# A change to a kernel

A Trainium2 kernel in Tile. Each change is traced through the code before it is run; then its result is given, and at the end why.

## The inputs

From the reference program:

~~~python
D_MODEL = 2048
BATCH = 1
SEQ = 256
DEPTH = 1
MIX_WIDTH = D_MODEL
HG_WIDTH = MIX_WIDTH // 2
DA_WIDTH = MIX_WIDTH - HG_WIDTH
HG_HEADS = 8
HG_DK = HG_WIDTH // HG_HEADS
HG_DV = HG_WIDTH // HG_HEADS
HG_CHUNK = 64
DA_HEADS = 8
DA_DV = DA_WIDTH // DA_HEADS
DA_DH = DA_DV // 2
Q_BLOCK = 128
D_FF = -(-8 * D_MODEL // (3 * 256)) * 256
EPS = 1e-6
LB_FLOOR = 1e-30
LB_CEIL = 1.0 - 1e-6
SPLIT_WIDTHS = [HG_WIDTH] * 5 + [DA_WIDTH] * 3
W_IN_COLS = sum(SPLIT_WIDTHS)
kernel_name = 'hybrid_hgrn2_diffattn_encoder'
_drawn_inputs = setup_inputs
def setup_inputs(seed: int = 0) -> dict:
    key = jax.random.key(seed)
    ks = jax.random.split(key, 16)
    f32 = jnp.float32
    def nrm(k, shape, scale):
        return jax.random.normal(k, shape, dtype=f32) * scale
    return {
        'x': nrm(ks[0], (BATCH, SEQ, D_MODEL), 1.0),
        'norm_mix_w': 1.0 + nrm(ks[1], (DEPTH, D_MODEL), 0.02),
        'w_in': nrm(ks[2], (DEPTH, D_MODEL, W_IN_COLS), D_MODEL ** -0.5),
        'hg_lb_logits': 1.0 + nrm(ks[3], (2, DEPTH, HG_WIDTH), 0.1),
        'hg_onorm_w': 1.0 + nrm(ks[4], (DEPTH, HG_DV), 0.02),
        'da_qnorm_w': 1.0 + nrm(ks[5], (DEPTH, DA_DH), 0.02),
        'da_knorm_w': 1.0 + nrm(ks[6], (DEPTH, DA_DH), 0.02),
        'da_lambda': nrm(ks[7], (DEPTH, 4, DA_DH), 0.1),
        'da_subln_w': 1.0 + nrm(ks[8], (DEPTH, DA_DV), 0.02),
        'w_out': nrm(ks[9], (DEPTH, MIX_WIDTH, D_MODEL), MIX_WIDTH ** -0.5),
        'norm_ffn_w': 1.0 + nrm(ks[10], (DEPTH, D_MODEL), 0.02),
        'w_gate': nrm(ks[11], (DEPTH, D_MODEL, D_FF), D_MODEL ** -0.5),
        'w_up': nrm(ks[12], (DEPTH, D_MODEL, D_FF), D_MODEL ** -0.5),
        'w_down': nrm(ks[13], (DEPTH, D_FF, D_MODEL), D_FF ** -0.5),
    }
def setup_inputs(seed=0):
    import zlib
    import numpy as np
    out = dict(_drawn_inputs(seed))
    spreads = {}
    factors = {'hg_onorm_w': 7.329,
     'da_qnorm_w': 5.378,
     'da_knorm_w': 5.414,
     'da_subln_w': 5.376,
     'norm_ffn_w': 4.564}
    for name, (base, spread) in spreads.items():
        noise = np.random.default_rng([zlib.crc32(name.encode()), seed]).standard_normal(out[name].shape)
        drawn = base * np.exp(spread * noise) if base else spread * noise
        out[name] = __import__('jax').numpy.asarray(drawn.astype(out[name].dtype))
    for name, factor in factors.items():
        out[name] = (out[name] * factor).astype(out[name].dtype)
    return out
~~~

## The kernel

This version passes the check below.

~~~python
import math
from collections import deque
from contextlib import ExitStack
import numpy as np
import concourse.bass as bass
import concourse.tile as tile
from concourse import mybir
from concourse.masks import make_identity
from concourse._compat import with_exitstack
F32 = mybir.dt.float32
F32R = mybir.dt.float32r
BF16 = mybir.dt.bfloat16
U8 = mybir.dt.uint8
AF = mybir.ActivationFunctionType
ALU = mybir.AluOpType
AX = mybir.AxisListType
PSUM = bass.MemoryType.PSUM
P = 128
SEQ = 256
TT = SEQ // P
NC = 512
HPC = NC // P
KG = 4
DH = 64
EPS = 1e-6
WARMUP, X_AT = 13, 4
X_CUTS = [2, 2]
KU = 2
RAW_BUFS, HL_BUFS, HAT_BUFS = 5, 3, 5
EVERY_IN, EVERY_OUT, EVERY_FFN, WIDTH = 1, 1, 2, 2
LB_FLOOR = 1e-30
LB_CEIL = 1.0 - 1e-6
LEVELS = [1, 2, 4, 8, 16, 32, 64]
LAM_INIT = 0.8 - 0.6 * math.exp(-0.3 * 0)
def sub_ap(t, off, dims):
    a = t[:] if not isinstance(t, bass.AP) else t
    return bass.AP(a.tensor, a.offset + off, [list(a.ap[0])] + [list(d) for d in dims])
@with_exitstack
def encoder_layer(ctx: ExitStack, tc: tile.TileContext, xT, xr, w_in, w_out, w_gate, w_up, w_down,
                  nmix_w, params,
                  dist, masks, out):
    nc = tc.nc
    NK = xT.shape[1]
    D = NK * P
    NCH_IN = w_in.shape[0]
    G = NCH_IN // 8
    NH = G * HPC
    NCH_D = w_out.shape[0]
    NF = w_gate.shape[0]
    NKF = NF * HPC
    NKG = NK // KG
    DEPTH = (params.shape[1] - NK - 4 - 4 * DH) // (2 * NH)
    const = ctx.enter_context(tc.tile_pool(name="const", bufs=1))
    wpool = ctx.enter_context(tc.tile_pool(name="wpool", bufs=4))
    big = ctx.enter_context(tc.tile_pool(name="big", bufs=1))
    small = ctx.enter_context(tc.tile_pool(name="small", bufs=4))
    mixctx = ctx.enter_context(ExitStack())
    mixp = mixctx.enter_context(tc.tile_pool(name="mixp", bufs=1))
    work = mixctx.enter_context(tc.tile_pool(name="work", bufs=2))
    ps_mm = ctx.enter_context(tc.tile_pool(name="ps_mm", bufs=3, space=PSUM))
    ps_tp = ctx.enter_context(tc.tile_pool(name="ps_tp", bufs=2, space=PSUM))
    ps_sc = ctx.enter_context(tc.tile_pool(name="ps_sc", bufs=3, space=PSUM))
    class Stream:
        def __init__(self, srcs):
            self.srcs, self.raw, self.parts = srcs, {}, {}
            self.nl = self.ns = self.at = 0
        def cuts(self, u):
            return [slice(k, k + 1) for k in range(KU)] if u == 0 else [slice(0, KU)]
        def load(self, upto):
            while self.nl <= min(upto, len(self.srcs) - 1):
                raw = wpool.tile([P, KU, NC], F32, tag="raw", name="raw", bufs=RAW_BUFS)
                for k in self.cuts(self.nl):
                    self.last_load = nc.sync.dma_start(out=raw[:, k, :], in_=self.srcs[self.nl][:, k, :])
                self.raw[self.nl] = raw
                self.nl += 1
        def split(self, upto):
            self.load(upto)
            while self.ns <= min(upto, len(self.srcs) - 1):
                raw = self.raw.pop(self.ns)
                hi = wpool.tile([P, KU, NC], F32R, tag="whi", name="whi", bufs=HL_BUFS)
                lo = wpool.tile([P, KU, NC], F32R, tag="wlo", name="wlo", bufs=HL_BUFS)
                for k in self.cuts(self.ns):
                    nc.scalar.copy(out=hi[:, k, :], in_=raw[:, k, :])
                    self.last_split = nc.vector.tensor_tensor(out=lo[:, k, :], in0=raw[:, k, :],
                                                              in1=hi[:, k, :].bitcast(F32), op=ALU.subtract)
                self.parts[self.ns] = (hi, lo)
                self.ns += 1
        def next(self):
            u = self.at
            self.at += 1
            self.load(u + HL_BUFS - 2 + RAW_BUFS)
            self.split(u + HL_BUFS - 2)
            return self.parts.pop(u)
    def halves(src):
        return [src[:, i * KU:(i + 1) * KU, :] for i in range(KG // KU)]
    nmw = const.tile([P, NK], F32, name="nmw")
    nc.scalar.dma_start(out=nmw, in_=nmix_w)
    h_hi = big.tile([P, NK, SEQ], F32R, tag="hhi", name="h_hi")
    h_lo = big.tile([P, NK, SEQ], F32R, tag="hlo", name="h_lo")
    xsb = big.tile([P, TT, D], F32, tag="x", name="xsb")
    order = []
    for g in range(G):
        order += [(1, g), (2, g), (0, g), (3, g), (4, g), (5, g), (6, g), (7, g)]
    KO1 = list(range(0, 2 * NH - HPC))
    KO2 = list(range(2 * NH - HPC, 2 * NH))
    srcs = []
    for kind, g in order:
        for kg in range(NKG):
            srcs += halves(w_in[kind * G + g, kg])
    for c in range(NCH_D):
        for kg in range(len(KO1) // KG):
            srcs += halves(w_out[c, kg])
    for c in range(NCH_D):
        srcs += halves(w_out[c, len(KO1) // KG])
    for f in range(NF):
        for w in (w_gate, w_up):
            for kg in range(NKG):
                srcs += halves(w[f, kg])
    for c in range(NCH_D):
        for kg in range(NKF // KG):
            srcs += halves(w_down[c, kg])
    stream = Stream(srcs)
    warm = const.tile([P, NC], BF16, name="warm")
    nc.vector.memset(warm, 0.0)
    wps = ps_tp.tile([P, NC], F32, tag="tp", name="wps")
    for _ in range(WARMUP):
        nc.tensor.matmul(out=wps, lhsT=warm[:, :P], rhs=warm, start=True, stop=True)
    def split_x(xt, k0, n):
        for k in range(n):
            kk = k0 + k
            nc.scalar.activation(out=h_hi[:, kk, :], in_=xt[:, kk % KG, :], func=AF.Copy, scale=nmw[:, kk:kk + 1])
            nc.vector.scalar_tensor_tensor(out=h_lo[:, kk, :], in0=xt[:, kk % KG, :], scalar=nmw[:, kk:kk + 1],
                                           in1=h_hi[:, kk, :].bitcast(F32), op0=ALU.mult, op1=ALU.subtract)
    k0 = 0
    for n in X_CUTS + [KG] * (NKG - 1):
        if k0 % KG == 0:
            xt = work.tile([P, KG, SEQ], F32, tag="zs", name="xt", bufs=2)
        nc.sync.dma_start(out=xt[:, k0 % KG:k0 % KG + n, :], in_=xT[:, k0:k0 + n, :])
        k0 += n
        upto = min(-(-k0 // KU) - 1, RAW_BUFS - 1)
        stream.load(upto)
        split_x(xt, k0 - n, n)
        if upto < HL_BUFS:
            stream.split(upto)
    ident = const.tile([P, P], F32, name="ident")
    make_identity(nc, ident)
    nhalf = const.tile([P, 8], F32, name="nhalf")
    nc.gpsimd.memset(nhalf, -0.5)
    dist_sb = const.tile([P, TT, SEQ], F32, name="dist_sb")
    masks_sb = const.tile([P, len(LEVELS), P], U8, name="masks_sb")
    vec = const.tile([P, params.shape[1]], F32, name="vec")
    nfw = vec[:, 0:NK]
    onw, qnw, kn1, slw = (vec[:, NK + i:NK + i + 1] for i in range(4))
    nlb = 2 * NH * DEPTH
    lbx = vec[:, NK + 4:NK + 4 + nlb].rearrange("p (a h l) -> p a h l", a=2, l=DEPTH)
    lq4 = vec[:, NK + 4 + nlb:].rearrange("p (a b d) -> p a b d", a=2, b=2)
    knw = const.tile([P, 2], F32, name="knw")
    lprod = const.tile([P, 2, DH], F32, name="lprod")
    lsum = const.tile([P, 2], F32, name="lsum")
    lexp = const.tile([P, 2], F32, name="lexp")
    lamv = const.tile([P, TT, 2], F32, name="lamv")
    lbm = const.tile([P, 2, NH], F32, name="lbm")
    lb = const.tile([P, 2, NH], F32, name="lb")
    lbf = const.tile([P, 2, NH], F32, name="lbf")
    oml = const.tile([P, 2, NH], F32, name="oml")
    lbd = const.tile([P, 2, NH], F32, name="lbd")
    ssq1 = const.tile([P, TT, NCH_D], F32, name="ssq1")
    rstd1 = const.tile([P, TT], F32, name="rstd1")
    def rsqrt_mean(ss, n, cols, name):
        v = small.tile([P, cols], F32, tag=f"v{cols}", name=name + "_v")
        nc.vector.tensor_scalar(out=v, in0=ss, scalar1=1.0 / n, scalar2=EPS, op0=ALU.mult, op1=ALU.add)
        r = small.tile([P, cols], F32, tag=f"r{cols}", name=name)
        nc.gpsimd.tensor_tensor(out=r, in0=v, in1=nhalf[:, :cols], op=ALU.pow)
        return r
    def token_rstd(ssq, r):
        tot = small.tile([P, TT], F32, tag="tot", name="tot")
        nc.vector.tensor_reduce(out=tot, in_=ssq, axis=AX.X, op=ALU.add)
        nc.vector.tensor_scalar(out=tot, in0=tot, scalar1=1.0 / D, scalar2=EPS, op0=ALU.mult, op1=ALU.add)
        nc.gpsimd.tensor_tensor(out=r, in0=tot, in1=nhalf[:, :TT], op=ALU.pow)
    def later(out, in_):
        with tc.issue_after(stream.last_load.ins):
            nc.sync.dma_start(out=out, in_=in_)
    def setup():
        for _ in range(X_AT):
            yield
        for c in range(NCH_D):
            cs = slice(c * NC, (c + 1) * NC)
            later(xsb[:, :, cs], xr[:, :, cs])
            for tt in range(TT):
                junk = work.tile([P, NC], F32, tag="junk", name="junk", bufs=1)
                nc.scalar.activation(out=junk, in_=xsb[:, tt, cs], func=AF.Square, accum_out=ssq1[:, tt, c:c + 1])
            yield
            yield
        token_rstd(ssq1, rstd1)
        yield
        later(vec, params)
        later(dist_sb, dist)
        yield
        masks_f = work.tile([P, len(LEVELS), P], F32, tag="pk", name="masks_f")
        later(masks_f, masks)
        nc.gpsimd.tensor_copy(out=masks_sb, in_=masks_f)
        yield
        nc.vector.memset(knw, 0.0)
        for m in range(2):
            nc.vector.tensor_copy(out=knw[m * DH:(m + 1) * DH, m:m + 1], in_=kn1[m * DH:(m + 1) * DH, :])
        nc.vector.tensor_scalar(out=qnw, in0=qnw, scalar1=DH ** -0.5, scalar2=None, op0=ALU.mult)
        nc.vector.tensor_scalar(out=slw, in0=slw, scalar1=1.0 - LAM_INIT, scalar2=None, op0=ALU.mult)
        nc.vector.tensor_tensor(out=lprod, in0=lq4[:, :, 0, :], in1=lq4[:, :, 1, :], op=ALU.mult)
        nc.vector.tensor_reduce(out=lsum, in_=lprod, axis=AX.X, op=ALU.add)
        nc.scalar.activation(out=lexp, in_=lsum, func=AF.Exp)
        nc.vector.memset(lamv, 1.0)
        for tt in range(TT):
            nc.vector.tensor_tensor(out=lamv[:, tt, 1:2], in0=lexp[:, 1:2], in1=lexp[:, 0:1], op=ALU.subtract)
            nc.vector.tensor_scalar(out=lamv[:, tt, 1:2], in0=lamv[:, tt, 1:2], scalar1=LAM_INIT, scalar2=None,
                                    op0=ALU.subtract)
        yield
        over_depth = lbm.unsqueeze(3).broadcast_to([P, 2, NH, DEPTH])
        nc.vector.tensor_reduce(out=lbm, in_=lbx, axis=AX.X, op=ALU.max)
        nc.vector.tensor_tensor(out=lbx, in0=lbx, in1=over_depth, op=ALU.subtract)
        nc.scalar.activation(out=lbx, in_=lbx, func=AF.Exp)
        nc.vector.tensor_reduce(out=lbm, in_=lbx, axis=AX.X, op=ALU.add)
        nc.vector.reciprocal(out=lbm, in_=lbm)
        nc.vector.tensor_tensor(out=lbx, in0=lbx, in1=over_depth, op=ALU.mult)
        nc.vector.tensor_tensor(out=lb, in0=lbx[:, :, :, 0], in1=lbx[:, :, :, 0], op=ALU.subtract)
        nc.vector.tensor_scalar(out=lb, in0=lb, scalar1=0.0, scalar2=LB_CEIL, op0=ALU.max, op1=ALU.min)
        nc.vector.tensor_scalar(out=lbf, in0=lb, scalar1=LB_FLOOR, scalar2=None, op0=ALU.max)
        nc.vector.tensor_scalar(out=oml, in0=lb, scalar1=-1.0, scalar2=1.0, op0=ALU.mult, op1=ALU.add)
        nc.vector.tensor_tensor(out=lbd, in0=lb, in1=lbf, op=ALU.subtract)
        yield
    side = deque([setup()])
    turn = [0]
    def pump():
        while side:
            i = turn[0] % min(WIDTH, len(side))
            turn[0] = i + 1
            try:
                next(side[i])
                return
            except StopIteration:
                del side[i]
                turn[0] = i
    def drain():
        while side:
            pump()
    def product(a_hi, a_lo, ks, accs, every):
        nu = len(ks) // KU
        slot = 0
        for i in range(nu):
            whi, wlo = stream.next()
            for tt in range(TT):
                acc = accs[tt]
                for k in range(KU):
                    kk = ks[i * KU + k]
                    hi = a_hi[:, kk, tt * P:(tt + 1) * P]
                    lo = a_lo[:, kk, tt * P:(tt + 1) * P]
                    first = i == 0 and k == 0
                    last = i == nu - 1 and k == KU - 1
                    nc.tensor.matmul(out=acc, lhsT=hi, rhs=whi[:, k, :], start=first, stop=False)
                    nc.tensor.matmul(out=acc, lhsT=hi, rhs=wlo[:, k, :], start=False, stop=False)
                    nc.tensor.matmul(out=acc, lhsT=lo, rhs=whi[:, k, :], start=False, stop=last)
                    slot += 1
                    if every and slot % every == 0:
                        pump()
    def new_accs(other=False):
        pool, tag = (ps_sc, "sc") if other else (ps_mm, "mm")
        return [pool.tile([P, NC], F32, tag=tag, name="acc") for _ in range(TT)]
    m_hi = mixp.tile([P, 2 * NH, SEQ], F32R, name="m_hi")
    m_lo = mixp.tile([P, 2 * NH, SEQ], F32R, name="m_lo")
    Q = 32
    def squares(dst, src):
        for qb in range(P // Q):
            for qa in range(P // Q):
                s = src[Q * qa:Q * qa + Q, :, :].rearrange("p t (k c) -> p t k c", c=P)[:, :, :, Q * qb:Q * qb + Q]
                d = dst[Q * qb:Q * qb + Q, :, :].rearrange("p k (t c) -> p t k c", c=P)[:, :, :, Q * qa:Q * qa + Q]
                with tc.issue_after(stream.last_split.ins):
                    nc.vector.transpose(out=d, in_=s)
                yield
    def put_mixed(src, head, w):
        tp = ps_tp.tile([P, NC], F32, tag="tp", name="tpo")
        for tt in range(TT):
            nc.tensor.transpose(out=tp[:, tt * P:(tt + 1) * P], in_=src[:, tt, :], identity=ident)
        nc.scalar.activation(out=m_hi[:, head, :], in_=tp[:, :SEQ], func=AF.Copy, scale=w)
        nc.vector.scalar_tensor_tensor(out=m_lo[:, head, :], in0=tp[:, :SEQ], scalar=w,
                                       in1=m_hi[:, head, :].bitcast(F32), op0=ALU.mult, op1=ALU.subtract)
    def gla_head(g, hl):
        while not all((kind, g) in kept for kind in (0, 1, 2)):
            yield
        zf, zb, zq = kept[1, g], kept[2, g], kept[0, g]
        head = g * HPC + hl
        cs = slice(hl * P, (hl + 1) * P)
        pk = work.tile([P, 4, SEQ], F32, tag="pk", name="pk")
        tt6 = work.tile([P, 6, SEQ], F32, tag="six", name="t6")
        t1 = tt6[:, 0:3, :]
        t2 = tt6[:, 3:6, :]
        ks = work.tile([P, SEQ], F32, tag="ks", name="ks")
        st = work.tile([P, TT, SEQ], F32, tag="st", name="st")
        for d, z in enumerate((zf, zb)):
            nc.scalar.activation(out=t1[:, d, :], in_=z[:, hl, :], func=AF.Sigmoid)
            nc.scalar.activation(out=pk[:, 2 + d, :], in_=z[:, hl, :], func=AF.Sigmoid, scale=-1.0)
        q = zq[:, hl, :]
        yield
        for d in range(2):
            nc.scalar.activation(out=t1[:, d, :], in_=t1[:, d, :], func=AF.Identity, scale=oml[:, d, head:head + 1],
                                 bias=lbf[:, d, head:head + 1])
            nc.scalar.activation(out=pk[:, 2 + d, :], in_=pk[:, 2 + d, :], func=AF.Identity,
                                 scale=oml[:, d, head:head + 1], bias=lbd[:, d, head:head + 1])
        nc.gpsimd.tensor_copy(out=t1[:, 2, :], in_=t1[:, 0, :])
        yield
        nc.vector.tensor_tensor(out=ks, in0=pk[:, 2, :], in1=pk[:, 3, :], op=ALU.add)
        nc.vector.tensor_tensor(out=pk[:, 0:2, :], in0=q.unsqueeze(1).broadcast_to([P, 2, SEQ]),
                                in1=t1[:, 1:3, :], op=ALU.mult)
        yield
        stf = st.rearrange("p j t -> p (j t)")
        sdiag = sub_ap(st, 0, [[SEQ + P, TT], [1, P]])
        tot = {"t": t1, "base": 0, "n": SEQ, "next": 0}
        def operands(m):
            hat = work.tile([P, 2, SEQ], F32, tag="hat", name="hat", bufs=HAT_BUFS)
            nb = SEQ // (2 * m)
            nc.scalar.copy(out=sub_ap(hat, 0, [[SEQ, 2], [2 * m, nb], [m, 2], [1, m]]),
                           in_=sub_ap(pk, 0, [[2 * SEQ, 2], [2 * m, nb], [SEQ + m, 2], [1, m]]))
            tcur, tbase, tn = tot["t"], tot["base"], tot["n"]
            for base, tb in ((2 * SEQ, 0), (0, tn)):
                ap = sub_ap(pk, base, [[2 * m, nb], [SEQ + m, 2], [1, m]])
                tap = sub_ap(tcur, tbase + tb + 1, [[2, nb], [tn - 1, 2], [0, m]])
                nc.vector.tensor_tensor(out=ap, in0=ap, in1=tap, op=ALU.mult)
            if m < LEVELS[-1]:
                nc.vector.tensor_tensor(out=sub_ap(t2, tot["next"], [[tn // 2, 3], [1, tn // 2]]),
                                        in0=sub_ap(tcur, tbase, [[tn, 3], [2, tn // 2]]),
                                        in1=sub_ap(tcur, tbase + 1, [[tn, 3], [2, tn // 2]]), op=ALU.mult)
                tot.update(t=t2, base=tot["next"], n=tn // 2)
                tot["next"] += 3 * (tn // 2)
            return hat
        def scores(sc, kk, qq):
            for j in range(TT):
                js = slice(j * P, (j + 1) * P)
                nc.tensor.matmul(out=sc[:, j, :], lhsT=kk[:, js], rhs=qq[:, js], start=True, stop=True)
        def put(li, sc):
            nc.vector.copy_predicated(sdiag, masks_sb[:, li, :].unsqueeze(1).broadcast_to([P, TT, P]), sc)
        for pair in ((None, 0), (1, 2), (3, 4), (5, 6)):
            hats = [None if li is None else operands(LEVELS[li]) for li in pair]
            yield
            sc = ps_sc.tile([P, 2, TT, P], F32, tag="sc", name="sc")
            for i, hat in enumerate(hats):
                if hat is None:
                    scores(sc[:, i, :, :], ks, q)
                else:
                    scores(sc[:, i, :, :], hat[:, 1, :], hat[:, 0, :])
            yield
            for i, li in enumerate(pair):
                if li is None:
                    nc.scalar.copy(out=sdiag, in_=sc[:, i, :, :])
                else:
                    put(li, sc[:, i, :, :])
            yield
        sc = ps_sc.tile([P, TT, P], F32, tag="sc", name="sc")
        nc.tensor.matmul(out=sc[:, 0, :], lhsT=pk[:, 2, 0:P], rhs=pk[:, 1, P:2 * P], start=True, stop=True)
        nc.tensor.matmul(out=sc[:, 1, :], lhsT=pk[:, 3, P:2 * P], rhs=pk[:, 0, 0:P], start=True, stop=True)
        nc.scalar.copy(out=stf[:, P:3 * P], in_=sc.rearrange("p j t -> p (j t)"))
        yield
        while (3, g) not in kept:
            yield
        v = kept[3, g]
        o = ps_sc.tile([P, TT, P], F32, tag="sc", name="og")
        for tt in range(TT):
            for j in range(TT):
                nc.tensor.matmul(out=o[:, tt, :], lhsT=st[:, j, tt * P:(tt + 1) * P], rhs=v[:, j, cs],
                                 start=j == 0, stop=j == TT - 1)
        yield
        ss = small.tile([P, TT], F32, tag="ss", name="ss")
        osb = work.tile([P, TT, P], F32, tag="osb", name="osb")
        for tt in range(TT):
            nc.scalar.activation(out=osb[:, tt, :], in_=o[:, tt, :], func=AF.Square, accum_out=ss[:, tt:tt + 1])
        r = rsqrt_mean(ss, P, TT, "rgla")
        yield
        while (4, g) not in kept:
            yield
        sg = kept[4, g]
        for tt in range(TT):
            nc.vector.scalar_tensor_tensor(out=osb[:, tt, :], in0=o[:, tt, :], scalar=r[:, tt:tt + 1],
                                           in1=sg[:, tt, cs], op0=ALU.mult, op1=ALU.mult)
        yield
        put_mixed(osb, head, onw[:, 0:1])
        yield
    def att_head(g, hl):
        while not all((kind, g) in kept for kind in (5, 6)):
            yield
        qn, kn = kept[5, g], kept[6, g]
        head = g * HPC + hl
        cs = slice(hl * P, (hl + 1) * P)
        qk = work.tile([P, 6, SEQ], F32R, tag="six", name="qk")
        zs = (qn[:, hl, :], kn[:, hl, :])
        ops = [(0, 1, 0, qnw[:, 0:1]), (2, 4, 1, knw[:, 0:1]), (3, 5, 1, knw[:, 1:2])]
        for hi, lo, i, w in ops:
            nc.scalar.activation(out=qk[:, hi, :], in_=zs[i], func=AF.Copy, scale=w)
        for hi, lo, i, w in ops:
            nc.vector.scalar_tensor_tensor(out=qk[:, lo, :], in0=zs[i], scalar=w,
                                           in1=qk[:, hi, :].bitcast(F32), op0=ALU.mult, op1=ALU.subtract)
        yield
        st = work.tile([P, TT, SEQ], F32, tag="st", name="at")
        sums = small.tile([P, TT, 2], F32, tag="sums", name="sums")
        pr = work.tile([P, TT, 2, SEQ], F32, tag="pk", name="pr")
        for tt in range(TT):
            sc = ps_sc.tile([P, 2, SEQ], F32, tag="sc", name="sca")
            tsl = slice(tt * P, (tt + 1) * P)
            nc.tensor.matmul(out=sc, lhsT=qk[:, 0, tsl], rhs=qk[:, 2:4, :], start=True, stop=False)
            nc.tensor.matmul(out=sc, lhsT=qk[:, 0, tsl], rhs=qk[:, 4:6, :], start=False, stop=False)
            nc.tensor.matmul(out=sc, lhsT=qk[:, 1, tsl], rhs=qk[:, 2:4, :], start=False, stop=True)
            yield
            nc.vector.scalar_tensor_tensor(out=pr[:, tt, :, :],
                                           in0=dist_sb[:, tt, :].unsqueeze(1).broadcast_to([P, 2, SEQ]),
                                           scalar=-(2.0 ** (-8.0 * (head + 1) / NH)), in1=sc,
                                           op0=ALU.mult, op1=ALU.add)
            nmax = small.tile([P, 2], F32, tag="nmax", name="nmax")
            nc.vector.tensor_reduce(out=nmax, in_=pr[:, tt, :, :], axis=AX.X, op=ALU.max, negate=True)
            for m in range(2):
                nc.scalar.activation(out=pr[:, tt, m, :], in_=pr[:, tt, m, :], func=AF.Exp, bias=nmax[:, m:m + 1],
                                     accum_out=sums[:, tt, m:m + 1])
            yield
        rr = small.tile([P, TT, 2], F32, tag="rr", name="rr")
        nc.vector.reciprocal(out=rr, in_=sums)
        nc.vector.tensor_tensor(out=rr, in0=rr, in1=lamv, op=ALU.mult)
        yield
        for tt in range(TT):
            p = pr[:, tt, :, :]
            nc.scalar.activation(out=p[:, 1, :], in_=p[:, 1, :], func=AF.Copy, scale=rr[:, tt, 1:2])
            nc.vector.scalar_tensor_tensor(out=p[:, 0, :], in0=p[:, 0, :], scalar=rr[:, tt, 0:1], in1=p[:, 1, :],
                                           op0=ALU.mult, op1=ALU.add)
            tpa = ps_tp.tile([P, TT, P], F32, tag="tp", name="tpa")
            for j in range(TT):
                nc.tensor.transpose(out=tpa[:, j, :], in_=p[:, 0, j * P:(j + 1) * P], identity=ident)
            nc.scalar.copy(out=st[:, :, tt * P:(tt + 1) * P], in_=tpa)
            yield
        while (7, g) not in kept:
            yield
        v = kept[7, g]
        o = ps_sc.tile([P, TT, P], F32, tag="sc", name="oa")
        for tt in range(TT):
            for j in range(TT):
                nc.tensor.matmul(out=o[:, tt, :], lhsT=st[:, j, tt * P:(tt + 1) * P], rhs=v[:, j, cs],
                                 start=j == 0, stop=j == TT - 1)
        yield
        ss = small.tile([P, TT], F32, tag="ss", name="ssa")
        osb = work.tile([P, TT, P], F32, tag="osb", name="osba")
        for tt in range(TT):
            nc.scalar.activation(out=osb[:, tt, :], in_=o[:, tt, :], func=AF.Square, accum_out=ss[:, tt:tt + 1])
        r = rsqrt_mean(ss, P, TT, "ratt")
        yield
        for tt in range(TT):
            nc.scalar.activation(out=osb[:, tt, :], in_=o[:, tt, :], func=AF.Copy, scale=r[:, tt:tt + 1])
        yield
        put_mixed(osb, NH + head, slw[:, 0:1])
        yield
    kept = {}
    def evac_in(kind, g, accs):
        if kind in (0, 1, 2, 5, 6):
            t = work.tile([P, TT, NC], F32, tag="zs", name=f"z{kind}", bufs=2)
        elif kind in (3, 7):
            t = work.tile([P, TT, NC], F32, tag="v", name="v")
        else:
            t = work.tile([P, TT, NC], F32, tag="sg", name="sg", bufs=1)
        for tt in range(TT):
            rs = rstd1[:, tt:tt + 1]
            if kind == 4:
                nc.scalar.activation(out=t[:, tt, :], in_=accs[tt], func=AF.Sigmoid, scale=rs)
                nc.vector.scalar_tensor_tensor(out=t[:, tt, :], in0=accs[tt], scalar=rs, in1=t[:, tt, :],
                                               op0=ALU.mult, op1=ALU.mult)
            else:
                nc.scalar.activation(out=t[:, tt, :], in_=accs[tt], func=AF.Copy, scale=rs)
        if kind in (5, 6):
            for tt in range(TT):
                sq = work.tile([P, NC], F32, tag="junk", name="sq", bufs=1)
                nc.scalar.activation(out=sq, in_=t[:, tt, :], func=AF.Square)
                ss = small.tile([P, 8], F32, tag="ss8", name="ss8")
                nc.vector.tensor_reduce(out=ss, in_=sq.rearrange("p (h d) -> p h d", d=DH), axis=AX.X, op=ALU.add)
                r = rsqrt_mean(ss, DH, 8, "rqk")
                tv = t[:, tt, :].rearrange("p (h d) -> p h d", d=DH)
                nc.vector.tensor_tensor(out=tv, in0=tv, in1=r.unsqueeze(2).broadcast_to([P, 8, DH]), op=ALU.mult)
        if kind in (0, 1, 2, 5, 6):
            side.append(turned(kind, g, t))
        else:
            kept[(kind, g)] = t
    def turned(kind, g, t):
        zt = work.tile([P, HPC, SEQ], F32, tag="zt", name=f"zt{kind}", bufs=3)
        yield from squares(zt, t)
        kept[(kind, g)] = zt
    for kind, g in order:
        accs = new_accs()
        product(h_hi, h_lo, list(range(NK)), accs, EVERY_IN)
        evac_in(kind, g, accs)
        if kind == 0:
            side.extend(gla_head(g, hl) for hl in range(HPC))
        if kind == 6:
            side.extend(att_head(g, hl) for hl in range(HPC))
    while len(side) > HPC:
        pump()
    for c in range(NCH_D):
        accs = new_accs()
        product(m_hi, m_lo, KO1, accs, EVERY_OUT)
        for tt in range(TT):
            xs = xsb[:, tt, c * NC:(c + 1) * NC]
            nc.vector.tensor_tensor(out=xs, in0=accs[tt], in1=xs, op=ALU.add)
    drain()
    h2_hi = big.tile([P, NK, SEQ], F32R, tag="hhi", name="h2_hi")
    h2_lo = big.tile([P, NK, SEQ], F32R, tag="hlo", name="h2_lo")
    ssq2 = const.tile([P, TT, NCH_D], F32, name="ssq2")
    for c in range(NCH_D):
        accs = new_accs()
        product(m_hi, m_lo, KO2, accs, 0)
        for tt in range(TT):
            xs = xsb[:, tt, c * NC:(c + 1) * NC]
            nc.vector.tensor_tensor(out=xs, in0=accs[tt], in1=xs, op=ALU.add)
            junk = work.tile([P, NC], F32, tag="junk", name="junk2", bufs=1)
            nc.scalar.activation(out=junk, in_=xs, func=AF.Square, accum_out=ssq2[:, tt, c:c + 1])
        for k2 in range(HPC // 2):
            tp = ps_tp.tile([P, 2, SEQ], F32, tag="tp", name="tpx")
            for k1 in range(2):
                kk = c * HPC + k2 * 2 + k1
                for tt in range(TT):
                    nc.tensor.transpose(out=tp[:, k1, tt * P:(tt + 1) * P], in_=xsb[:, tt, kk * P:(kk + 1) * P],
                                        identity=ident)
            for k1 in range(2):
                kk = c * HPC + k2 * 2 + k1
                nc.scalar.activation(out=h2_hi[:, kk, :], in_=tp[:, k1, :], func=AF.Copy, scale=nfw[:, kk:kk + 1])
                nc.vector.scalar_tensor_tensor(out=h2_lo[:, kk, :], in0=tp[:, k1, :], scalar=nfw[:, kk:kk + 1],
                                               in1=h2_hi[:, kk, :].bitcast(F32), op0=ALU.mult, op1=ALU.subtract)
    rstd2 = const.tile([P, TT], F32, name="rstd2")
    token_rstd(ssq2, rstd2)
    mixctx.close()
    ffn = ctx.enter_context(tc.tile_pool(name="ffn", bufs=2))
    u_hi = ffn.tile([P, NKF, SEQ], F32R, name="u_hi", bufs=1)
    u_lo = ffn.tile([P, NKF, SEQ], F32R, name="u_lo", bufs=1)
    def put_u(f, u):
        ut = ffn.tile([P, HPC, SEQ], F32, tag="ut", name="ut")
        yield from squares(ut, u)
        for k2 in range(HPC // 2):
            us = ut[:, k2 * 2:k2 * 2 + 2, :]
            ksl = slice(f * HPC + k2 * 2, f * HPC + k2 * 2 + 2)
            nc.scalar.copy(out=u_hi[:, ksl, :], in_=us)
            nc.vector.tensor_tensor(out=u_lo[:, ksl, :], in0=us, in1=u_hi[:, ksl, :].bitcast(F32), op=ALU.subtract)
            yield
    for f in range(NF):
        accs = new_accs()
        product(h2_hi, h2_lo, list(range(NK)), accs, EVERY_FFN)
        u = ffn.tile([P, TT, NC], F32, tag="u", name="u")
        for tt in range(TT):
            nc.scalar.activation(out=u[:, tt, :], in_=accs[tt], func=AF.Silu, scale=rstd2[:, tt:tt + 1])
        accs = new_accs(other=True)
        product(h2_hi, h2_lo, list(range(NK)), accs, EVERY_FFN)
        for tt in range(TT):
            nc.vector.scalar_tensor_tensor(out=u[:, tt, :], in0=accs[tt], scalar=rstd2[:, tt:tt + 1],
                                           in1=u[:, tt, :], op0=ALU.mult, op1=ALU.mult)
        side.append(put_u(f, u))
    for c in range(NCH_D):
        accs = new_accs(other=c % 2 == 0)
        product(u_hi, u_lo, list(range(NKF)), accs, EVERY_FFN if c == 0 else 0)
        for tt in range(TT):
            xs = xsb[:, tt, c * NC:(c + 1) * NC]
            nc.vector.tensor_tensor(out=xs, in0=accs[tt], in1=xs, op=ALU.add)
            nc.sync.dma_start(out=out[tt * P:(tt + 1) * P, c * NC:(c + 1) * NC], in_=xs)
def _pieces(w):
    k, n = w.shape
    return w.reshape(k // (KG * P), KG, P, n // NC, NC).transpose(3, 0, 2, 1, 4)
def _layout(i):
    d = i["x"].shape[-1]
    nk = d // P
    x = i["x"].reshape(SEQ, d)
    nh = i["hg_lb_logits"].shape[-1] // P
    dep = i["hg_lb_logits"].shape[1]
    t = np.arange(SEQ)
    dist = np.abs(t[:, None] - t[None, :]).astype(np.float32)
    s = np.arange(P)
    masks = np.zeros((P, len(LEVELS), P), np.float32)
    for li, m in enumerate(LEVELS):
        masks[:, li, :] = (s[:, None] // (2 * m) == s[None, :] // (2 * m)) & (s[:, None] // m != s[None, :] // m)
    col = lambda a, r: np.tile(a.reshape(-1), r).reshape(P, 1)
    return {
        "xT": x.T.reshape(nk, P, SEQ).transpose(1, 0, 2),
        "xr": x.reshape(TT, P, d).transpose(1, 0, 2),
        "w_in": _pieces(i["w_in"][0]),
        "w_out": _pieces(i["w_out"][0]),
        "w_gate": _pieces(i["w_gate"][0]),
        "w_up": _pieces(i["w_up"][0]),
        "w_down": _pieces(i["w_down"][0]),
        "nmix_w": i["norm_mix_w"].reshape(nk, P).T,
        "params": np.concatenate([
            i["norm_ffn_w"].reshape(nk, P).T,
            col(i["hg_onorm_w"], 1), col(i["da_qnorm_w"], 2), col(i["da_knorm_w"], 2), col(i["da_subln_w"], 1),
            i["hg_lb_logits"].reshape(2, dep, nh, P).transpose(3, 0, 2, 1).reshape(P, 2 * nh * dep),
            np.broadcast_to(i["da_lambda"].reshape(1, 4 * DH), (P, 4 * DH))], axis=1),
        "dist": dist.reshape(TT, P, SEQ).transpose(1, 0, 2),
        "masks": masks,
    }
def kernel(**inputs):
    import concourse.bacc as _bacc
    from concourse.bass_utils import run_bass_kernel_spmd as _run
    arrays = {k: np.asarray(v) for k, v in inputs.items()}
    d = arrays["x"].shape[-1]
    arrays = {f"in_{k}": np.ascontiguousarray(v) for k, v in _layout(arrays).items()}
    nc = _bacc.Bacc("TRN2", target_bir_lowering=False, num_devices=1)
    args = [nc.dram_tensor(k, a.shape, mybir.dt.from_np(a.dtype), kind="ExternalInput").ap()
            for k, a in arrays.items()]
    args.append(nc.dram_tensor("out", (SEQ, d), F32, kind="ExternalOutput").ap())
    with tile.TileContext(nc, schedule_with_timeline_sim=True) as tc:
        encoder_layer(tc, *args)
    r = _run(nc, [arrays], core_ids=[0])
    return np.asarray(r.results[0]["out"]).reshape(1, SEQ, d)
~~~

## The check

Each version is built for the chip and then run in the instruction-level simulator with its race detector on. The run must end, and the outputs must be finite and agree with the reference within bounds. A version can fail by a data race, a semaphore race, a deadlock, NaN or inf, wrong values, a read of memory that it has not written, or a refusal by the build. The simulator fills memory that was never written with NaN and refuses most reads of bytes that still belong to an earlier tile. Tile gives a tile its slot at its first write; tiles of one tag take their slots in the order in which the code first writes them, while other ready work may be reordered; a deadlock over slots is found when the kernel is built.

## Change 1, to the kernel above

~~~diff
--- before.py
+++ after.py
@@ -154,7 +154,6 @@
     nlb = 2 * NH * DEPTH
     lbx = vec[:, NK + 4:NK + 4 + nlb].rearrange("p (a h l) -> p a h l", a=2, l=DEPTH)
     lq4 = vec[:, NK + 4 + nlb:].rearrange("p (a b d) -> p a b d", a=2, b=2)
-    knw = const.tile([P, 2], F32, name="knw")
     lprod = const.tile([P, 2, DH], F32, name="lprod")
     lsum = const.tile([P, 2], F32, name="lsum")
     lexp = const.tile([P, 2], F32, name="lexp")
@@ -200,9 +199,6 @@
         later(masks_f, masks)
         nc.gpsimd.tensor_copy(out=masks_sb, in_=masks_f)
         yield
-        nc.vector.memset(knw, 0.0)
-        for m in range(2):
-            nc.vector.tensor_copy(out=knw[m * DH:(m + 1) * DH, m:m + 1], in_=kn1[m * DH:(m + 1) * DH, :])
         nc.vector.tensor_scalar(out=qnw, in0=qnw, scalar1=DH ** -0.5, scalar2=None, op0=ALU.mult)
         nc.vector.tensor_scalar(out=slw, in0=slw, scalar1=1.0 - LAM_INIT, scalar2=None, op0=ALU.mult)
         nc.vector.tensor_tensor(out=lprod, in0=lq4[:, :, 0, :], in1=lq4[:, :, 1, :], op=ALU.mult)
@@ -388,13 +384,17 @@
         head = g * HPC + hl
         cs = slice(hl * P, (hl + 1) * P)
         qk = work.tile([P, 6, SEQ], F32R, tag="six", name="qk")
-        zs = (qn[:, hl, :], kn[:, hl, :])
-        ops = [(0, 1, 0, qnw[:, 0:1]), (2, 4, 1, knw[:, 0:1]), (3, 5, 1, knw[:, 1:2])]
-        for hi, lo, i, w in ops:
-            nc.scalar.activation(out=qk[:, hi, :], in_=zs[i], func=AF.Copy, scale=w)
-        for hi, lo, i, w in ops:
-            nc.vector.scalar_tensor_tensor(out=qk[:, lo, :], in0=zs[i], scalar=w,
-                                           in1=qk[:, hi, :].bitcast(F32), op0=ALU.mult, op1=ALU.subtract)
+        q, k = qn[:, hl, :], kn[:, hl, :]
+        halves_of = [(slice(0, DH), slice(DH, P)), (slice(DH, P), slice(0, DH))]
+        for m, (own, other) in enumerate(halves_of):
+            nc.scalar.activation(out=qk[own, m, :], in_=q[own, :], func=AF.Copy, scale=qnw[own, :])
+            nc.scalar.activation(out=qk[own, 2 + m, :], in_=k[own, :], func=AF.Copy, scale=kn1[own, :])
+            nc.scalar.activation(out=qk[other, 2 + m, :], in_=k[own, :], func=AF.Copy, scale=kn1[own, :])
+        for m, (own, other) in enumerate(halves_of):
+            nc.vector.scalar_tensor_tensor(out=qk[other, m, :], in0=q[own, :], scalar=qnw[own, :],
+                                           in1=qk[own, m, :].bitcast(F32), op0=ALU.mult, op1=ALU.subtract)
+            nc.vector.scalar_tensor_tensor(out=qk[own, 4, :], in0=k[own, :], scalar=kn1[own, :],
+                                           in1=qk[own, 2 + m, :].bitcast(F32), op0=ALU.mult, op1=ALU.subtract)
         yield
         st = work.tile([P, TT, SEQ], F32, tag="st", name="at")
         sums = small.tile([P, TT, 2], F32, tag="sums", name="sums")
@@ -402,9 +402,9 @@
         for tt in range(TT):
             sc = ps_sc.tile([P, 2, SEQ], F32, tag="sc", name="sca")
             tsl = slice(tt * P, (tt + 1) * P)
-            nc.tensor.matmul(out=sc, lhsT=qk[:, 0, tsl], rhs=qk[:, 2:4, :], start=True, stop=False)
-            nc.tensor.matmul(out=sc, lhsT=qk[:, 0, tsl], rhs=qk[:, 4:6, :], start=False, stop=False)
-            nc.tensor.matmul(out=sc, lhsT=qk[:, 1, tsl], rhs=qk[:, 2:4, :], start=False, stop=True)
+            for m, (own, _) in enumerate(halves_of):
+                nc.tensor.matmul(out=sc[:, m, :], lhsT=qk[:, m, tsl], rhs=qk[:, 2 + m, :], start=True, stop=False)
+                nc.tensor.matmul(out=sc[:, m, :], lhsT=qk[own, m, tsl], rhs=qk[own, 4, :], start=False, stop=True)
             yield
             nc.vector.scalar_tensor_tensor(out=pr[:, tt, :, :],
                                            in0=dist_sb[:, tt, :].unsqueeze(1).broadcast_to([P, 2, SEQ]),
~~~

### Trace

1. The hunks, in order.
- Hunk 1 removes the const tile `knw` [128, 2].
- Hunk 2 removes the memset of `knw` and the two copies from `kn1` on VectorE in `setup`.
- Hunk 3 rewrites the fill of `qk` [128, 6, 256] F32R, tag "six": six ScalarE activations and four VectorE `scalar_tensor_tensor` per head, on partition halves 0:64 and 64:128, some writing the other half. Row 5 is no longer written.
- Hunk 4 replaces three matmuls of N=512 into `sc` [128, 2, 256] (tag "sc", one 2 KiB bank) by two groups of two matmuls of N=256; the second of each group has K=64.

2. Removed `knw`. Is the name still used? Its only reader was the `ops` list, which hunk 3 deletes. `kn1` is `vec[:, NK+2]`, written by `later(vec, params)` in `setup`. `setup` heads `side` and ends after about 18 of its turns, during the first product of 32 pumps or soon after; `att_head` is added only at kind 6. So the DMA into `vec` and the scaling of `qnw` are traced before the new reads, and Tile orders them. `col(da_knorm_w, 2)` puts weight d on partitions d and 64+d, so `kn1[own]` is right for either half. The removed block carried only Tile's dependencies on `knw` and `vec`, nothing another reader relied on.

3. Contents of `qk` after hunk 3. Write q0, k0 for partitions 0:64 of the head and q1, k1 for 64:128.
- m=0, own 0:64: row 0 lower = hi(q0); row 2 lower = hi(k0); row 2 upper = hi(k0).
- m=1, own 64:128: row 1 upper = hi(q1); row 3 upper = hi(k1); row 3 lower = hi(k1).
- VectorE m=0: row 0 upper = lo(q0); row 4 lower = lo(k0).
- VectorE m=1: row 1 lower = lo(q1); row 4 upper = lo(k1).
Rows 0 to 4 are written on all 128 partitions and 256 columns. Is row 5 read? The matmuls read rows `m`, `2 + m` and 4 only, so the stale bytes of row 5, left by an earlier "six" tile, are never touched.

4. Arithmetic of hunk 4, tt=0 and tt=1 alike.
- m=0, first matmul: K=128, lhsT row 0 = [hi(q0); lo(q0)], rhs row 2 = [hi(k0); hi(k0)], giving hi·hi + lo·hi. Second: lhsT `qk[0:64, 0, tsl]` = hi(q0), rhs `qk[0:64, 4, :]` = lo(k0), giving hi·lo.
- m=1, first: [lo(q1); hi(q1)] against [hi(k1); hi(k1)]. Second: `qk[64:128, 1, tsl]` = hi(q1) against `qk[64:128, 4, :]` = lo(k1).
These are the same three terms per map that the zero-padded form produced, in `sc[:, 0, :]` and `sc[:, 1, :]`. Shapes agree: lhsT [K, 128], rhs [K, 256], out [128, 256].

5. Written-bits. Both groups lie in one bank: columns 0:256 and 256:512. Does the second `start=True` spoil the first group? The order is m0 start, m0 stop, m1 start, m1 stop. The Trainium skill, page "PSUM — Partial Sum Buffer", states that `first_mm` clears the bits of the bank and not the data, and that matmuls start and complete in program order. Group 0 is finished before the clear, its data stays, and nothing accumulates on it later. Group 1's first matmul sets the bits on 256:512 and its second adds there.

6. Operand start partitions on VectorE. For `out=qk[other, m, :]`, the inputs `q[own]`, `qnw[own]` and `qk[own, m]` all start on the same partition: 0 for m=0, 64 for m=1. The Trainium skill, page "VectorE: DVE Perf Modes", says the back end refuses `scalar_tensor_tensor` when the SBUF inputs, pointer scalar included, start differently, and that the hang needs two inputs in different quadrants. Neither holds here. Its model of held instructions tracks input and output quadrants separately, so an output starting at 64 with inputs at 0 is a form it covers. The second call has everything on `own`.

7. ScalarE write across halves: `out=qk[other, 2 + m, :], in_=k[own, :], scale=kn1[own, :]`. Input and scale start together, and the output starts at 64 or 0 with 64 partitions, on a quadrant boundary. An operand is a start address and the instruction carries one channel count, which this form fits. Whether the builder accepts a shifted output on ScalarE the Trainium skill does not say; this remains a small open risk of refusal. Neighbours on ScalarE write disjoint row and half pairs, and each VectorE read of a hi half follows its writer in the trace under the name `qk`.

8. Row tiles in one bank. The four matmuls per tt all write the bank of `sc`, on all four quadrants (M=128). Their row positions come from where the operands start:
- m0 first: rows 0:128.
- m0 second: rows 0:64, row tile at 0.
- m1 first: rows 0:128.
- m1 second: rows 64:128, row tile at 64.
So one PSUM tile now receives writes from the row tile at 0 and from the row tile at 64. The PSUM page of step 5 says different row tiles may not reach the same bank at once, that software has to synchronise them, and that such writes raise the collision error at four or more columns. Tile gives two TensorE instructions queue order only, with no semaphore, and that order does not suffice across row tiles of one tiling mode; each of these needs its own PSUM tile, or there has to be a wait or an explicit drain between them. Here `sc = ps_sc.tile([P, 2, SEQ], ...)` is a single tile for both.

9. Does the full-height matmul between them separate the two? It shares rows 0:64 with the one before and rows 64:128 with the one after, so on the array each neighbour pair overlaps in rows and a real overlap of the two K=64 matmuls is unlikely. But it is a position in the queue, not a wait: no line makes m1's second matmul wait for the completion of m0's second. The pair `lhsT=qk[0:64, 0, tsl]` and `lhsT=qk[64:128, 1, tsl]` writes one bank with nothing beyond queue order, first at g=0, hl=0, tt=0 and again at every tt of all 8 heads.

10. Remaining places. The reader `in1=sc` follows all four matmuls in the trace and Tile orders it. Tags, slot counts and yields are unchanged, so no new slot cycle arises; SBUF shrinks by `knw`.

11. Weighing. Values, written-bits and coverage of `qk` close, so E, F and G drop out. A refusal would come first, either for the shifted ScalarE output, the K=64 F32R operands, or a builder check on row tiles, but no printed line or stated rule forces it. The firmest fault is step 8: two row tiles writing the bank of `sc` without a semaphore. A pass is possible if the intervening K=128 matmul counts as ordering. The forecast is a PSUM bank conflict reported as a data race in the first `att_head`.

Verdict before the run: it fails with a data race (chance of passing: 42 in 100).

### Result

The version failed with a data race.

~~~text
PsumBankConflict: PSUM bank conflict (core 0): PE WRITE(sca_1994) and the earlier PE WRITE(sca_1994) both use PSUM bank 5, partitions 0-31, and nothing orders them: the earlier instruction is PE instruction #898 and engine PE is only synchronized with PE instructions through #878. PSUM collision: two Tensor Engine matmuls from different row tiles (stationary operands at SBUF partitions 0 and 64, tiling mode 64x128) write the same PSUM bank quadrant (partitions 0-127 and 0-127) without ordering. The PE array runs different row tiles of one tiling mode concurrently; on trn2 this is NRT error 1004 (PSUM_COLLISION) at 4 or more fp32 columns per matmul and silently wrong sums at 1-2 columns.
Prior Instruction I-1996 :  PE Matmult out=[dt.float32@sca_1994_set:[[512, 128], [1, 256]]] in=[dt.float32r@qk_1952_set+1024:[[1536, 64], [1, 256]], dt.float32r@qk_1952_set:[[1536, 64], [1, 128]]] start_tensor_calc=False stop_tensor_calc=True tile_size=(64, 128) tile_position=(0, 0)  update:S[PE_49]+=8
Current Instruction I-1998 :  PE Matmult wait:S[DVE_49]>=338 out=[dt.float32@sca_1994_set+256:[[512, 128], [1, 256]]] in=[dt.float32r@qk_1952_set+99328:[[1536, 64], [1, 256]], dt.float32r@qk_1952_set+98560:[[1536, 64], [1, 128]]] start_tensor_calc=False stop_tensor_calc=True tile_size=(64, 128) tile_position=(64, 0)  update:S[PE_49]++1
~~~

## Trying a fix

Step 8 found it. I-1996 is m0's K=64 matmul at tile_position (0, 0), I-1998 is m1's at (64, 0), both into sca_1994 in bank 5. PE's synchronisation stops at #878, before #898. Each map needs its own PSUM tile.

~~~diff
--- before.py
+++ after.py
@@ -401,14 +401,14 @@
         pr = work.tile([P, TT, 2, SEQ], F32, tag="pk", name="pr")
         for tt in range(TT):
-            sc = ps_sc.tile([P, 2, SEQ], F32, tag="sc", name="sca")
+            scs = [ps_sc.tile([P, SEQ], F32, tag="sc", name="sca") for _ in range(2)]
             tsl = slice(tt * P, (tt + 1) * P)
             for m, (own, _) in enumerate(halves_of):
-                nc.tensor.matmul(out=sc[:, m, :], lhsT=qk[:, m, tsl], rhs=qk[:, 2 + m, :], start=True, stop=False)
-                nc.tensor.matmul(out=sc[:, m, :], lhsT=qk[own, m, tsl], rhs=qk[own, 4, :], start=False, stop=True)
-            yield
-            nc.vector.scalar_tensor_tensor(out=pr[:, tt, :, :],
-                                           in0=dist_sb[:, tt, :].unsqueeze(1).broadcast_to([P, 2, SEQ]),
-                                           scalar=-(2.0 ** (-8.0 * (head + 1) / NH)), in1=sc,
-                                           op0=ALU.mult, op1=ALU.add)
+                nc.tensor.matmul(out=scs[m], lhsT=qk[:, m, tsl], rhs=qk[:, 2 + m, :], start=True, stop=False)
+                nc.tensor.matmul(out=scs[m], lhsT=qk[own, m, tsl], rhs=qk[own, 4, :], start=False, stop=True)
+            yield
+            for m in range(2):
+                nc.vector.scalar_tensor_tensor(out=pr[:, tt, m, :], in0=dist_sb[:, tt, :],
+                                               scalar=-(2.0 ** (-8.0 * (head + 1) / NH)), in1=scs[m],
+                                               op0=ALU.mult, op1=ALU.add)
             nmax = small.tile([P, 2], F32, tag="nmax", name="nmax")
             nc.vector.tensor_reduce(out=nmax, in_=pr[:, tt, :, :], axis=AX.X, op=ALU.max, negate=True)
~~~

Live tiles never share a bank, so the two K=64 matmuls write different banks, and a reused slot first waits for its VectorE reader. PSUM stays at 3 + 2 + 3 = 8 banks. Two attention heads can ask for four "sc" tiles against three slots, but the blocked write waits on a read that needs only earlier matmuls. A slot deadlock or a hidden fault behind this first stop remains a modest risk. Chance of passing: 84 in 100.

The patched version passed the check.

The run confirms that one PSUM tile per map closes the conflict and that no slot deadlock follows; the patched version was not run on a chip. The patch cures the fault and keeps every K=64 matmul. It gives up one "sc" slot more per `tt` and splits one VectorE pass into two. "first waits for its VectorE reader" is too narrow: ScalarE also reads "sc" tiles, as in `nc.scalar.copy(out=sdiag, in_=sc[:, i, :, :])`.

## Why change 1 failed

The rule is in the message and in the Trainium skill, page "PSUM — Partial Sum Buffer": different row tiles of one tiling mode may not write one bank quadrant at once. Before the change every matmul into `sc` had K=128, so there was only one row tile.

On a chip an overlap at 256 columns gives error 1004; whether the K=128 matmul between them prevents the overlap is not run.

The trace in hindsight. Steps 8 and 9 decided it and hold: two row tiles write one bank, and the one wait that I-1998 carries, `S[DVE_49]>=338`, does not order it after I-1996. The result settles the open doubts: the build accepted the shifted ScalarE output of step 7 and the K=64 F32R operands of step 11, and the checker does not count the intervening K=128 matmul as ordering. Step 9's "a real overlap of the two K=64 matmuls is unlikely" was a guess about the array, and no run settles it. The shifted writes and the K=64 matmuls remain in the patched version, which supports steps 4, 6 and 7 for the simulator only.

To carry over. When a change slices matmul operands to partition ranges such as 0:64 and 64:128, list the row tile and PSUM bank of each matmul. Two row tiles of one tiling mode writing one bank quadrant need separate PSUM tiles, or a real wait or an explicit drain between them, and a full-height matmul queued between them is not a wait.
